# A change to a kernel

A Trainium2 kernel in raw Bass. Each change is traced through the code before it is run; then its result is given, and at the end why.

## The inputs

From the reference program:

~~~python
D_MODEL = 2048
BATCH = 1
SEQ = 256
DEPTH = 1
N_MIXERS = 2
N_META = 16
CONV_WIDTH = 31
HEAD_DIM = 64
N_HEADS = D_MODEL // HEAD_DIM
N_KV_HEADS = N_HEADS // 8
GROUP = N_HEADS // N_KV_HEADS
WINDOW = 128
BLOCK = 128
N_BUCKETS = 32
MAX_DISTANCE = 128
D_FF = ((8 * D_MODEL + 3 * 256 - 1) // (3 * 256)) * 256
QKV_WIDTH = (N_HEADS + 2 * N_KV_HEADS) * HEAD_DIM
RMS_EPS = 1e-6
LN_EPS = 1e-5
NEG_INF = -1e30
CHUNK = 64
FOX_HEADS = 8
FOX_HEAD_DIM = 128
FOX_WIDTH = FOX_HEADS * FOX_HEAD_DIM
Q_BLOCK = 128
FORGET_BIAS_INIT = 3.0
POOL_WINDOWS = (2, 4, 8, 16)
POOL_GROUPS = len(POOL_WINDOWS)
POOL_WIDTH = 1024
POOL_GROUP_DIM = POOL_WIDTH // POOL_GROUPS
N_BRANCHES = 2
IN_SPLITS = (
    FOX_WIDTH,
    2 * FOX_WIDTH,
    3 * FOX_WIDTH,
    3 * FOX_WIDTH + FOX_HEADS,
    3 * FOX_WIDTH + FOX_HEADS + POOL_WIDTH,
)
IN_COLS = 3 * FOX_WIDTH + FOX_HEADS + POOL_WIDTH + N_BRANCHES * D_MODEL
PEER_HEADS = 8
PEER_KEYS = 128
PEER_EXPERTS = PEER_KEYS * PEER_KEYS
def setup_inputs(seed=0):
    out = dict(first_inputs(seed))
    for name, value in second_inputs(seed + 1).items():
        if name != "x":
            out[name + "_2"] = value
    return out
def setup_inputs(seed=0):
    import zlib
    import numpy as np
    out = dict(_drawn_inputs(seed))
    spreads = {}
    factors = {'norm_ffn_post': 3.568,
     'norm1_g_2': 5.072,
     'q_norm_g_2': 8.0,
     'k_norm_g_2': 22.011,
     'pool_scale_2': 17.574,
     'norm2_g_2': 30.344}
    for name, (base, spread) in spreads.items():
        noise = np.random.default_rng([zlib.crc32(name.encode()), seed]).standard_normal(out[name].shape)
        drawn = base * np.exp(spread * noise) if base else spread * noise
        out[name] = jnp.asarray(drawn.astype(out[name].dtype))
    for name, factor in factors.items():
        out[name] = (out[name] * factor).astype(out[name].dtype)
    return out
~~~

## The kernel

This version passes the check below. Parts that the changes do not touch are left out, as marked.

~~~python
from contextlib import ExitStack, contextmanager
import numpy as np
import concourse.bass as bass
from concourse import mybir
D = 2048
T, META = 256, 16
TT = T // 128
KT = D // 128
L = META + T
FF = 5632
TAPS = 31
HEADS, HD = 8, 128
POOL_W = 1024
POOL_WINDOWS = (2, 4, 8, 16)
PADP = 16
PH, TOPK, NKEYS = 8, 16, 128
# ... lines 17 to 22 stand in the diff
          ("merge", 48), ("w_out_2", 16), ("query", 16)]
NPANELS = sum(n for _, n in PANELS)
COLUMNS = [("g_mix", KT), ("b_a", KT), ("b_g", KT), ("w_dw", KT * TAPS), ("b_dw", KT), ("ln_g", KT),
           ("ln_b", KT), ("g_ffn", KT), ("g_norm1", KT), ("g_q", 1), ("g_k", 1), ("pool_scale", 8)]
COL = {}
for _name, _n in COLUMNS:
    COL[_name] = sum(n for _, n in COLUMNS[:len(COL)])
NCOLS = sum(n for _, n in COLUMNS)
# ... lines 31 to 33 left out
def per_round(**signals):
    full, empty = signals.pop("full", {}), signals.pop("empty", {})
    out = dict(signals)
    out.update({f"full{b}": k for b, k in full.items()})
    out.update({f"empty{b}": k for b, k in empty.items()})
    if "used" in out:
        out["split"] = out["hi"] = out["used"]
        out["quad"] = out["used"] // 4
    return out
def each(banks, k=1):
    return {b: k for b in banks}
PER_ROUND = {
# ... lines 46 to 52 stand in the diff
    "qk": per_round(used=4, full=each((0, 1, 2)), empty=each(range(4))),
    "forget": per_round(z_step=2, z_ln=1, logf=1, full=each((6, 7)), empty=each((6, 7))),
    "qknorm": per_round(qsq=1, root=1, qkn=1, full=each((6, 7)), empty=each((6, 7))),
    "v": per_round(used=4, full={4: 1}, empty=each((4, 5))),
    "cum": per_round(lfb=1, full={6: 1}, empty={6: 1}),
# ... lines 58 to 99 left out
class Counts:
    def __init__(self):
        self.base, self.low = {}, {}
    def after(self, key, k):
        base = self.base.get(key, 0)
        assert isinstance(base, int) or self.low.get(key, 0) + k > 0, (key, k)
        return base + k
    @contextmanager
    def rounds(self, engine, stage, times=1, **own):
        per = {**PER_ROUND[stage], **own}
        start, low = dict(self.base), dict(self.low)
        if times == 1:
            yield 0
            start, low = self.base, self.low
        else:
            with engine.Fori(0, times) as i:
                self.base = {**start, **{key: start.get(key, 0) + i * k for key, k in per.items()}}
                yield i
        self.base = {**start, **{key: start.get(key, 0) + times * k for key, k in per.items()}}
        self.low = {**low, **{key: low.get(key, 0) + times * k for key, k in per.items()}}
    def past(self, stage, times=1):
        for key, k in PER_ROUND[stage].items():
            self.base[key] = self.base.get(key, 0) + times * k
            self.low[key] = self.low.get(key, 0) + times * k
def wait(engine, semaphore, value):
    if not (isinstance(value, int) and value <= 0):
        engine.wait_ge(semaphore, value)
def two_layers(nc, stream, dense_u, columns, x, meta, b_out, g_mix_post, g_ffn_post, g_norm2, w_forget,
# ... lines 128 to 130 left out
    K = 1024
    at = (nc.sbuf_base + 63) // 64 * 64
    names = set()
    def place(name, shape, offset, dt=f32):
        assert name not in names
        names.add(name)
        return nc.alloc_sbuf_tensor_at(name, shape, dt, offset=offset)
    def keep(name, shape, dt=f32):
        nonlocal at
        t = place(name, shape, at, dt)
        at += (int(np.prod(shape[1:])) * 4 + 63) // 64 * 64
        return t
    before_cols = at
    cols = keep("s_cols", [128, NCOLS])
    before_ident = at
    ident = keep("s_ident", [128, 128])
    before_ones = at
    ones = keep("s_ones", [128, 128])
    tri_ones = keep("s_tri_ones", [128, 2 * 128])
    causal = keep("s_causal", [128, 128])
    before_group = at
    group_sb = keep("s_group_w", [128, 4, 2, 256])
    before_wf = at
    wf_raw = keep("s_wf_raw", [128, KT, HEADS])
# ... lines 155 to 161 stand in the diff
    den = keep("s_den", [128, TT * HEADS])
    inv_count = keep("s_inv_count", [128, 16])
    inv_count_i = keep("s_inv_count_i", [128, 16], mybir.dt.int32)
    xres = keep("s_xres", [128, TT, D])
    ring0 = at
    raw = [keep(f"s_raw{i}", [128, 2048]) for i in range(4)]
    w_hi = [keep(f"s_w_hi{i}", [128, 2048], f32r) for i in range(2)]
    w_lo = [keep(f"s_w_lo{i}", [128, 2048], f32r) for i in range(2)]
    a_hi = keep("s_a_hi", [128, KT, L], f32r)
    a_lo = keep("s_a_lo", [128, KT, L], f32r)
    S = at
# ... lines 173 to 175 left out
    meta_sb = place("s_meta", [META, D], S + 16 * K)
    cvg = place("s_cvg", [128, 4, TAPS - 1 + L], S + 0)
    cacc = place("s_cacc", [128, 2, T], S + 5 * K)
    sig = place("s_sig", [128, 4, L], S + 9 * K)
    cvo = place("s_cvo", [128, KT, T], S + 16 * K)
# ... lines 181 to 186 stand in the diff
    yrow = place("s_yrow", [128, TT, D], S + 0)
    gained = place("s_gained", [128, TT, D], S + 32 * K)
    sg = place("s_sg", [128, 2, T], S + 32 * K)
    hf = place("s_hf", [128, 4, T], S + 34 * K)
    h_hi = place("s_h_hi", [128, 4, T], S + 38 * K, f32r)
    h_lo = place("s_h_lo", [128, 4, T], S + 42 * K, f32r)
    qk = place("s_qk", [128, 2 * HEADS, T], S + 0)
    vrow = place("s_vrow", [128, TT, HEADS * HD], S + 16 * K)
    pin = place("s_pin", [128, 8, PADP + T], S + 24 * K)
# ... lines 196 to 216 left out
    NU, NV, NW, NH, BATCH, LAG = 4, 8, 4, 4, 4, 4
    ROUTES, GROUPS = TT * PH, TOPK // BATCH
# ... lines 219 to 267 left out
    with ExitStack() as ctx:
        bank = [ctx.enter_context(nc.psum_tensor(f"bank{b}", [128, 512], f32)) for b in range(8)]
        def sem(name):
            return ctx.enter_context(nc.semaphore(name))
        raw_loaded = [sem(f"raw_loaded{i}") for i in range(4)]
        hi_ready = sem("hi_ready")
        split_ready = sem("split_ready")
        xs_late_ready = sem("xs_late_ready")
        panel_used = sem("panel_used")
        bank_full = [sem(f"bank_full{b}") for b in range(8)]
        bank_empty = [sem(f"bank_empty{b}") for b in range(8)]
        dve_passed = sem("dve_passed")
        dve_step = sem("dve_step")
        pool_step = sem("pool_step")
# ... lines 282 to 284 left out
        const_ready, stat_clear = sem("const_ready"), sem("stat_clear")
        evac_hi = sem("evac_hi")
        ssq_ready = sem("ssq_ready")
        ms_ready = sem("ms_ready")
        root_ready = sem("root_ready")
        rstd_ready = sem("rstd_ready")
# ... lines 291 to 298 stand in the diff
        hhi_ready, hlo_ready = sem("hhi_ready"), sem("hlo_ready")
        wfhi_ready, wflo_ready = sem("wfhi_ready"), sem("wflo_ready")
        counts_ready = sem("counts_ready")
        z_step, z_ln, logf_ready = sem("z_step"), sem("z_ln"), sem("logf_ready")
# ... lines 303 to 324 left out
        def _(sp):
# ... lines 326 to 328 left out
            sp.dma_start(cols[:, :], columns).then_inc(cols_loaded, 16)
            for s in range(4):
                sp.dma_start(raw[s][:, :], stream[s]).then_inc(raw_loaded[s], 16)
            panels = stream.rearrange("(q s) p n -> q s p n", s=4)
            with sp.Fori(1, NPANELS // 4) as q:
                for s in range(4):
                    sp.wait_ge(panel_used, q * 4 + (s - 4 + 1 + 1))
                    sp.dma_start(raw[s][:, :], panels[bass.ds(q, 1), s].rearrange("a p n -> (a p) n"))\
                        .then_inc(raw_loaded[s], 16)
            for d in range(2 * DENSE):
                if d == DENSE:
                    sp.wait_ge(panel_used, NPANELS + 1 + DENSE)
                    sp.dma_start(xn_late[:, :], put_by[0]).then_inc(xn_back, 16)
                    sp.dma_start(xres_late[:, :], put_by[1]).then_inc(xres_back, 16)
                sp.wait_ge(panel_used, NPANELS + 1 + d + 1 - (2 if d >= 2 else 4))
                src = dense_u[d] if d < DENSE else expert_v[(d - DENSE) * NKEYS:(d - DENSE + 1) * NKEYS, :]
                sp.dma_start(raw[d % 2][:, :], src).then_inc(raw_loaded[d % 2], 16)
            for t in range(TT):
                for c in range(4):
                    sp.wait_ge(out_ready, 4 * t + c + 1)
                    part = slice(c * 512, (c + 1) * 512)
                    sp.dma_start(out[t * 128:(t + 1) * 128, part], out_row[:, t, part]).then_inc(stored, 16)
            sp.wait_ge(stored, 16 * 4 * TT)
        @block.gpsimd
        def _(pool):
            n = Counts()
            pool.memset(ident[:, :], 0.0).then_inc(pool_step, 1)
            pool.memset(ones[:, :], 1.0).then_inc(pool_step, 1)
# ... lines 357 to 364 stand in the diff
            pool.affine_select(out=tri_ones[:, :], in_=tri_ones[:, :], compare_op=ALU.is_ge, fill=0.0,
                               base=0, pattern=[[1, 256]], channel_multiplier=-1).then_inc(const_ready, 1)
            pool.affine_select(out=causal[:, :], in_=causal[:, :], compare_op=ALU.is_ge, fill=MASKED,
                               base=0, pattern=[[-1, 128]], channel_multiplier=1).then_inc(const_ready, 1)
            for row, src in ((bout_row, b_out), (gmix_row, g_mix_post), (gffn_row, g_ffn_post)):
# ... lines 370 to 372 left out
            pool.dma_start(group_sb[:, :, :, :], group_w).then_inc(small_loaded, 16)
            def step(ins):
                ins.then_inc(pool_step, 1)
                n.base["pool_step"] += 1
# ... lines 377 to 383 stand in the diff
            link(pool.memset(pin[:, :, 0:PADP], 0.0))
            for g, w in enumerate(POOL_WINDOWS):
                src, s = pin[:, 2 * g:2 * g + 2, :], 1
# ... lines 387 to 392 left out
                early = slice(PADP, PADP + w - 1)
                late = slice(PADP + w - 1, PADP + T)
                some = mixed[:, 2 * g:2 * g + 2, :]
                step(pool.tensor_scalar(some[:, :, w - 1:], src[:, :, late], 1.0 / w, None, ALU.mult))
# ... lines 397 to 403 stand in the diff
            pool.wait_ge(xn_ready, TT)
            pool.dma_start(put_by[0], xn[:, 1, :]).then_inc(late_stored, 16)
            pool.dma_start(put_by[1], xres[:, 1, :]).then_inc(late_stored, 16)
            pool.wait_ge(panel_used, NPANELS + 1)
            def gather_u(k):
# ... lines 409 to 412 left out
                wait(pool, dot_ready, k + 1 - NU)
# ... lines 414 to 416 left out
            def gather_v(k):
# ... lines 418 to 425 left out
                wait(pool, v_used, (k - NV) // 4 + 1)
# ... lines 427 to 435 left out
        def _(act):
            n = Counts()
            def col(name, k):
                return cols[:, COL[name] + k:COL[name] + k + 1]
            def split_hi(c):
                s = (c + 1) % 4
                act.wait_ge(raw_loaded[s], n.after("quad", (c + 1) // 4 + 1) * 16)
                act.wait_ge(panel_used, n.after("used", c))
                act.activation(w_hi[s % 2][:, :], raw[s][:, :], ACT.Copy).then_inc(hi_ready, 1)
# ... lines 445 to 450 left out
            def root(k, width=TT):
                act.wait_ge(ms_ready, n.after("ms", k))
                act.activation(stat[:, 4:4 + width], stat[:, 4:4 + width], ACT.Sqrt).then_inc(root_ready, 1)
# ... lines 454 to 466 left out
            with n.rounds(act, "norm0"):
                act.wait_ge(stat_clear, 1)
# ... lines 469 to 477 left out
                act.wait_ge(rstd_ready, n.after("rstd", 1))
                act.activation(xs0[:, 0, :], xres[:, 0, :], ACT.Copy, scale=stat[:, 4:5]).then_inc(xs_ready, 1)
                act.activation(meta_sb[:, :], meta_sb[:, :], ACT.Copy, scale=stat[0:META, 6:7]).then_inc(xs_ready, 1)
                act.wait_ge(cols_loaded, 16)
                for t, b in ACT_BANKS:
                    act.wait_ge(bank_full[4 * t + b], n.after(f"full{4 * t + b}", 1))
                    for q in range(4):
                        k = 4 * b + q
# ... lines 486 to 515 stand in the diff
                root(1)
                sums_of_squares(xres, xs, (res_ready, "res"))
                root(2)
                act.wait_ge(rstd_ready, n.after("rstd", 1))
# ... lines 520 to 525 left out
            with n.rounds(act, "ffn", FF // 512):
                for blk in range(2):
# ... lines 528 to 530 left out
                    for j in range(2):
# ... lines 532 to 535 left out
                        else:
                            act.wait_ge(panel_used, n.after("used", c0 + 2))
# ... lines 538 to 540 left out
                    for j in range(2):
                        b = c0 + 2 + j
                        act.wait_ge(bank_empty[b], n.after(f"empty{b}", 1))
                        act.activation(h_hi[:, 2 * blk + j, :], hf[:, 2 * blk + j, :], ACT.Copy).then_inc(hhi_ready, 1)
# ... lines 545 to 715 left out
            def spreads(g):
                act.wait_ge(hid_ready, g + 1)
                wait(act, v_used, g + 1 - NW)
                for s in range(4):
                    for q in range(4):
                        own = slice(q * Q, (q + 1) * Q)
                        ins = act.activation(spread[g % NW][s * Q:(s + 1) * Q, q, :], ident[own, own], ACT.Copy,
                                             scale=hid[g % NH][own, s:s + 1])
# ... lines 724 to 734 left out
            def one_keys(f):
# ... lines 736 to 739 left out
                for token in range(4 * f, 4 * f + 4):
                    ins = act.activation(one_key[:, token % 8 * NKEYS:(token % 8 + 1) * NKEYS], iota_f[:, :], ACT.Abs, scale=-1.0,
                                         bias=slots_t[t][:, SLOTS + token % 128:SLOTS + token % 128 + 1])
                ins.then_inc(distance_ready, 1)
                four = one_key[:, f % 2 * 4 * NKEYS:(f % 2 + 1) * 4 * NKEYS]
# ... lines 745 to 764 left out
        def _(dve):
            n = Counts()
            def col(name, k):
                return cols[:, COL[name] + k:COL[name] + k + 1]
            def step(ins):
                ins.then_inc(dve_step, 1)
                n.base["dve_step"] = n.base.get("dve_step", 0) + 1
            def settled(back=0):
                dve.wait_ge(dve_step, n.base["dve_step"] - back)
            def link(ins):
                step(ins)
                settled()
            def split_lo(c):
                s = (c + 1) % 4
                dve.wait_ge(hi_ready, n.after("hi", c + 1))
                dve.tensor_tensor(w_lo[s % 2][:, :], raw[s][:, :], w_hi[s % 2][:, :].bitcast(f32), ALU.subtract)\
                    .then_inc(split_ready, 1)
# ... lines 782 to 785 left out
            def inverse(k, width=TT):
                dve.wait_ge(root_ready, n.after("root", k))
                dve.reciprocal(stat[:, 4:4 + width], stat[:, 4:4 + width]).then_inc(rstd_ready, 1)
            def transposed_lo(gain, offset):
                for t in range(TT):
                    for b in range(4):
                        dve.wait_ge(evac_hi, n.after("evac", 4 * t + b + 1))
                        if not gain:
                            four = slice(4 * b, 4 * b + 4), slice(t * 128, (t + 1) * 128)
# ... lines 795 to 797 left out
                        for q in range(4):
                            k = 4 * b + q
                            where = slice(offset + t * 128, offset + (t + 1) * 128)
                            ins = dve.scalar_tensor_tensor(
# ... lines 802 to 808 stand in the diff
            with n.rounds(dve, "norm0"):
                mean_square(1, 3)
                inverse(1, 3)
                dve.wait_ge(rstd_ready, n.after("rstd", 1))
                dve.tensor_scalar(xs0[:, 1, :], xres[:, 1, :], stat[:, 5:6], None, ALU.mult).then_inc(xs_late_ready, 1)
# ... lines 814 to 819 left out
                dve.wait_ge(panel_used, n.after("used", 1))
                gains = cols[:, COL["g_mix"]:COL["g_mix"] + KT].unsqueeze(2).to_broadcast([128, KT, META])
                dve.tensor_tensor(a_f[:, :, 0:META], bank[0][:, 0:KT * META].rearrange("p (k m) -> p k m", k=KT), gains,
                                  ALU.mult).then_inc(bank_empty[0], 1)
                link(dve.memset(cvg[:, :, 0:TAPS - 1], 0.0))
# ... lines 825 to 888 stand in the diff
                    step(dve.tensor_tensor(gained[:, t, :], yrow[:, t, :], row[:, :], ALU.mult))
                dve.wait_ge(root_ready, n.after("root", 1))
                link(dve.reciprocal(stat[:, 4:4 + TT], stat[:, 4:4 + TT]))
                for t in range(TT):
                    dve.scalar_tensor_tensor(xres[:, t, :], gained[:, t, :], stat[:, 4 + t:5 + t], xres[:, t, :],
                                             ALU.mult, ALU.add).then_inc(res_ready, 1)
# ... lines 895 to 901 left out
            with n.rounds(dve, "ffn", FF // 512):
                for blk in range(2):
# ... lines 904 to 906 left out
                    for j in range(2):
# ... lines 908 to 911 left out
                        else:
                            dve.wait_ge(panel_used, n.after("used", c0 + 4))
                        dve.tensor_tensor(hf[:, f, :], sg[:, j, :], bank[b][:, 0:T], ALU.mult).then_inc(bank_empty[b], 1)
                        dve.wait_ge(hhi_ready, n.after("hhi", f + 1))
                        dve.tensor_tensor(h_lo[:, f, :], hf[:, f, :], h_hi[:, f, :].bitcast(f32), ALU.subtract).then_inc(hlo_ready, 1)
                for c in range(8, 12):
                    split_lo(c)
                for b in range(8):
                    t, c = (1, b) if b < 4 else (0, b - 4)
                    if b == 7:
                        dve.wait_ge(panel_used, n.after("used", 12))
# ... lines 923 to 948 left out
            def head_norm(g, c):
                with n.rounds(dve, "qknorm"):
# ... lines 951 to 958 left out
                    four = qk[:, 4 * g:4 * g + 4, :]
# ... lines 960 to 1159 left out
            def dot(k):
# ... lines 1161 to 1166 left out
                dve.tensor_tensor_reduce(out=product_out[:, :], in0=u_slot[k % NU][:, :], in1=xn_late[:, :] if t else xn[:, 0, :],
                                         scale=1.0, scalar=0.0, op0=ALU.mult, op1=ALU.add,
                                         accum_out=adot[g % NH][:, s:s + 1]).then_inc(dot_ready, 1)
            def one_keys_2(m):
# ... lines 1171 to 1174 left out
                first = 8 * m % 128
# ... lines 1176 to 1180 left out
            def gated(group):
# ... lines 1182 to 1186 left out
                some = ha[:, :, 16 * group:16 * (group + 1)]
# ... lines 1188 to 1213 left out
            for half in range(2):
                some = slice(half * 8, (half + 1) * 8)
# ... lines 1216 to 1250 left out
        def _(pe):
            n = Counts()
            def into(b, k):
                wait(pe, bank_empty[b], n.after(f"empty{b}", k))
            def panel(c):
                pe.wait_ge(split_ready, n.after("split", c))
# ... lines 1257 to 1261 left out
            def transposes(src, ready, key):
                for t in range(TT):
                    pe.wait_ge(ready, n.after(key, t + 1))
# ... lines 1265 to 1270 left out
            def feature_major(banks, tokens, c0, panels, kper, k, only=None, ready=None):
                width = len(banks) * 128
                for c in only or range(panels):
                    s = panel(c0 + c)
                    for j, b in enumerate(banks):
                        for kk in range(kper):
# ... lines 1277 to 1279 left out
                            if ready and j == 0 and kt % 4 == 0:
                                pe.wait_ge(bank_empty[4 + kt // 4], ready[kt // 4])
                            where = slice(kk * width + j * 128, kk * width + (j + 1) * 128)
                            right = tokens(kt)
                            ins = product(bank[b][:, 0:right[0].shape[-1]], (w_hi[s][:, where], w_lo[s][:, where]), right,
                                          kt == 0, kt == panels * kper - 1)
                        if j == len(banks) - 1:
                            ins.then_inc(panel_used, 1)
                        elif c == panels - 1:
# ... lines 1289 to 1302 stand in the diff
                        if t == TT - 1:
                            ins.then_inc(panel_used, 1)
                        elif c == 3:
                            ins.then_inc(bank_full[b], 1)
# ... lines 1307 to 1309 left out
            with n.rounds(pe, "norm0"):
                for t, ready in ((0, xs_ready), (1, xs_late_ready)):
                    pe.wait_ge(ready, 1)
# ... lines 1313 to 1317 left out
                pe.wait_ge(xs_ready, n.after("xs", 2))
                into(0, 1)
                for k in range(KT):
                    ins = pe.transpose(bank[0][:, k * META:(k + 1) * META], meta_sb[:, k * 128:(k + 1) * 128], ident[0:META, 0:META])
# ... lines 1322 to 1350 stand in the diff
            with n.rounds(pe, "ffn", FF // 512):
                for blk in range(2):
                    feature_major((4 * blk, 4 * blk + 1), tokens, 4 * blk, 2, 8, 0, ready=None if blk else ready)
                    feature_major((4 * blk + 2, 4 * blk + 3), tokens, 4 * blk + 2, 2, 8, 0)
                for f in range(4):
# ... lines 1356 to 1367 left out
                    ins.then_inc(panel_used, 1)
            with n.rounds(pe, "post"):
                transposes(xs, xs_ready, "xs")
            ready = [n.after(f"empty{b}", 0) for b in range(4, 8)]
# ... lines 1372 to 1398 left out
            def cumulative():
                with n.rounds(pe, "cum"):
                    pe.wait_ge(logf_ready, 1)
                    into(6, 0)
                    first, second = fg[:, 5, 0:HEADS], fg[:, 5, HEADS:2 * HEADS]
# ... lines 1404 to 1452 left out
            with n.rounds(pe, "gates_1"):
                for r in range(HEADS // 2):
                    with n.rounds(pe, "heads"):
                        for e in range(2):
# ... lines 1457 to 1460 left out
                            pe.transpose(bank[e][:, 256:384], lg1[:, h, 128:256], ident[:, :]).then_inc(bank_full[e], 1)
# ... lines 1462 to 1473 left out
            with n.rounds(pe, "merge", 3):
                with n.rounds(pe, "gates_0"):
                    first_four(0, 1, 2, 3)
                with n.rounds(pe, "gates_1"):
                    gates_1()
                with n.rounds(pe, "branches"):
# ... lines 1480 to 1486 stand in the diff
            def key_scores(two):
                with n.rounds(pe, "keys_6" if two % 2 else "keys_4"):
                    for t in range(TT):
                        b = 4 + (2 * two + t) % 4
                        into(b, 0)
# ... lines 1492 to 1505 left out
            def residual(t):
                for c in range(4):
                    part = slice(c * 512, (c + 1) * 512)
                    ins = pe.matmul(bank[4 * t + c][:, :], ident[:, :], xres_late[:, part] if t else xres[:, 0, part], start=True, stop=False)
                return ins
            def dense_u_panel(d):
# ... lines 1512 to 1518 left out
                ins.then_inc(panel_used, 1)
# ... lines 1520 to 1545 left out
            def adds(g):
                t, last = g // (PH * GROUPS), g == ROUTES * GROUPS - 1
# ... lines 1548 to 1587 left out
def laid_out(a):
# ... lines 1589 to 1596 left out
    w_in = a["conv_w_in"][0].reshape(KT, 128, 2, KT, 128).transpose(3, 2, 1, 0, 4)
    first = w_in.reshape(-1, 128, 2048)
    gate_up = np.stack([narrow(a["ffn_w_gate"][0]), narrow(a["ffn_w_up"][0])], 1)
    ffn = np.concatenate([gate_up.reshape(FF // 512, 8, 128, 2048), a["ffn_w_down"][0].reshape(FF // 512, 4, 128, 2048)], 1)
# ... lines 1601 to 1641 left out
~~~

## The check

Each version is built for the chip and then run in the instruction-level simulator with its race detector on. The run must end, and the outputs must be finite and agree with the reference within bounds. A version can fail by a data race, a semaphore race, a deadlock, NaN or inf, wrong values, a read of memory that it has not written, or a refusal by the build. The simulator fills memory that was never written with NaN and refuses most reads of bytes that still belong to an earlier tile. The race detector takes semaphore waits and drains, with what follows from them, as order. Queue order serves between TensorE's matmuls and transposes, except in the row-tile case below; on another engine it does not order a compute instruction's write after an earlier compute instruction's read, whatever the distance. It also counts as data races, when nothing orders them, two engines on one PSUM bank and 32-partition quadrant, reads included; two matmuls from different row tiles of one tiling mode into one bank and quadrant; and two Pool instructions in which different Q7 cores both read or both write the same 16 partitions, the cores being counted from each operand's start partition. A wait on an engine's compute instruction covers its earlier compute instructions. Most reads of SBUF or PSUM bytes last written under another tensor's name are refused, padding included.

## Change 1, to the kernel above

~~~diff
--- before.py
+++ after.py
@@ -17,6 +17,7 @@
 SLOTS = PH * TOPK
 DENSE = 32
 RMS_EPS, LN_EPS = 1e-6, 1e-5
+DIAG = 14
 LOWEST = -3.0e38
 MASKED = -1.0e30
 PANELS = [("w_in", 32), ("w_out", 16), ("ffn", 132), ("qk", 16), ("pin", 8), ("v", 8),
@@ -46,7 +47,8 @@
     "norm0": dict(per_round(ssq=1, ms=1, root=1, rstd=1, xs=2, full=each(BANKS8),
                             empty={**each(BANKS8), 0: 2}), used=1),
     "w_in": dict(per_round(used=8, conv=4, empty=each(BANKS8)), split=0, hi=0),
-    "ln": per_round(split=1, hi=1, dev=4, dev_sq=4, root=1, ln=4, silu=KT // 4, silu_hi=4, act=4, full=each((0, 1)), empty=each((0, 1))),
+    "first_panel": per_round(split=1, hi=1),
+    "ln": per_round(root=1, ln=7, silu=7, silu_hi=7, act=7, full=each((0, 1)), empty=each((0, 1))),
     "w_out": per_round(used=4, full={0: 1}, empty=each((0, 1))),
     "post": per_round(ssq=2, ms=2, root=2, rstd=1, xs=TT, res=TT, evac=8, full=each(BANKS8), empty=each(BANKS8)),
     "ffn": per_round(used=12, hhi=4, hlo=4, full={**each((0, 2, 4, 6), 2), **each((1, 3, 5))}, empty=each(BANKS8, 2)),
@@ -155,7 +157,7 @@
     wf_hi = keep("s_wf_hi", [128, KT, HEADS], f32r)
     wf_lo = keep("s_wf_lo", [128, KT, HEADS], f32r)
     fb = keep("s_forget_bias", [128, HEADS])
-    stat = keep("s_stat", [128, 8])
+    stat = keep("s_stat", [128, 16])
     fg = keep("s_forget", [128, 6, TT * HEADS])
     cq = keep("s_cq", [128, TT * HEADS])
     negmax = keep("s_negmax", [128, TT * HEADS])
@@ -181,6 +183,12 @@
     sq = place("s_sq", [128, KT, T], S + 32 * K)
     mean = place("s_mean", [128, T], S + 48 * K)
     rstd = place("s_rstd", [128, T], S + 49 * K)
+    shift = place("s_shift", [128, T], S + 74 * K)
+    mean_sq = place("s_mean_sq", [128, T], S + 75 * K)
+    xsum = place("s_xsum", [128, T], S + 76 * K)
+    a_lo_at = S - (KT * L * 4 + 63) // 64 * 64
+    halves = place("s_halves", [128, 4, T], a_lo_at)
+    diag = place("s_diag", [128, DIAG, 128], a_lo_at + 5 * K)
     bout_row = place("s_bout_row", [128, D], S + 50 * K)
     gmix_row = place("s_gmix_row", [128, D], S + 58 * K)
     gffn_row = place("s_gffn_row", [128, D], S + 66 * K)
@@ -291,8 +299,10 @@
         xs_ready = sem("xs_ready")
         res_ready = sem("res_ready")
         conv_ready = sem("conv_ready")
-        dev_ready = sem("dev_ready")
-        dev_sq_ready = sem("dev_sq_ready")
+        sample_ready, sample_full, shift_ready = sem("sample_ready"), sem("sample_full"), sem("shift_ready")
+        shifted_ready, square_ready = sem("shifted_ready"), sem("square_ready")
+        sum_ready, square_sum_ready = sem("sum_ready"), sem("square_sum_ready")
+        diag_ready, taps_full = sem("diag_ready"), sem("taps_full")
         ln_ready = sem("ln_ready")
         silu_ready, silu_hi = sem("silu_ready"), sem("silu_hi")
         act_ready = sem("act_ready")
@@ -357,8 +367,7 @@
             pool.memset(tri_ones[:, :], 1.0).then_inc(pool_step, 1)
             pool.memset(causal[:, :], 0.0).then_inc(pool_step, 1)
             pool.iota(inv_count_i[:, :], pattern=[[1, 16]], base=1, channel_multiplier=0).then_inc(pool_step, 1)
-            pool.memset(a_lo[:, :, T:L].bitcast(f32), 0.0).then_inc(pool_step, 1)
-            n.base["pool_step"] = 6
+            n.base["pool_step"] = 5
             pool.wait_ge(pool_step, n.base["pool_step"])
             pool.affine_select(out=ident[:, :], in_=ident[:, :], compare_op=ALU.not_equal, fill=1.0,
                                base=0, pattern=[[-1, 128]], channel_multiplier=1).then_inc(const_ready, 1)
@@ -377,7 +386,30 @@
             def link(ins):
                 step(ins)
                 pool.wait_ge(pool_step, n.base["pool_step"])
-            for stage, times in (("norm0", 1), ("w_in", 4), ("ln", 1), ("w_out", 4), ("post", 2), ("ffn", FF // 512), ("qk", 4), ("forget", 1), ("pin", 2)):
+            pool.wait_ge(conv_ready, 8)
+            link(pool.tensor_tensor(sq[:, 0:4, :], cvo[:, 0:4, :], cvo[:, 4:8, :], ALU.add))
+            link(pool.tensor_tensor(sq[:, 0:2, :], sq[:, 0:2, :], sq[:, 2:4, :], ALU.add))
+            pool.tensor_tensor(xsum[:, :], sq[:, 0, :], sq[:, 1, :], ALU.add).then_inc(sample_ready, 1)
+            pool.wait_ge(shift_ready, 1)
+            pool.wait_ge(conv_ready, 12)
+            for g in range(3):
+                four = cvo[:, 4 * g:4 * g + 4, :]
+                pool.tensor_tensor(four, four, shift[:, :].unsqueeze(1).to_broadcast([128, 4, T]), ALU.subtract)\
+                    .then_inc(shifted_ready, 1)
+            pool.wait_ge(shifted_ready, 3)
+            link(pool.tensor_tensor(halves[:, :, :], cvo[:, 0:4, :], cvo[:, 4:8, :], ALU.add))
+            link(pool.tensor_tensor(halves[:, :, :], halves[:, :, :], cvo[:, 8:12, :], ALU.add))
+            link(pool.tensor_tensor(halves[:, 0:2, :], halves[:, 0:2, :], halves[:, 2:4, :], ALU.add))
+            pool.tensor_tensor(xsum[:, :], halves[:, 0, :], halves[:, 1, :], ALU.add).then_inc(sum_ready, 1)
+            pool.wait_ge(square_ready, 3)
+            link(pool.tensor_tensor(sq[:, 0:4, :], sq[:, 0:4, :], sq[:, 4:8, :], ALU.add))
+            link(pool.tensor_tensor(sq[:, 0:4, :], sq[:, 0:4, :], sq[:, 8:12, :], ALU.add))
+            link(pool.tensor_tensor(sq[:, 0:2, :], sq[:, 0:2, :], sq[:, 2:4, :], ALU.add))
+            pool.tensor_tensor(sq[:, 0, :], sq[:, 0, :], sq[:, 1, :], ALU.add).then_inc(square_sum_ready, 1)
+            for c in range(2):
+                pool.wait_ge(hi_ready, c + 1)
+                pool.tensor_tensor(w_lo[c][:, :], raw[c][:, :], w_hi[c][:, :].bitcast(f32), ALU.subtract).then_inc(split_ready, 1)
+            for stage, times in (("norm0", 1), ("w_in", 4), ("first_panel", 1), ("ln", 1), ("w_out", 4), ("post", 2), ("ffn", FF // 512), ("qk", 4), ("forget", 1), ("pin", 2)):
                 n.past(stage, times)
             pool.wait_ge(counts_ready, 1)
             pool.wait_ge(bank_empty[3], n.after("empty3", 0))
@@ -397,7 +429,7 @@
                 link(pool.tensor_tensor(some[:, :, 0:w - 1], src[:, :, early],
                                         inv_count[:, 0:w - 1].unsqueeze(1).to_broadcast([128, 2, w - 1]), ALU.mult))
                 pool.tensor_tensor(some, some, own[:, :, PADP:], ALU.subtract).then_inc(mixed_ready, 1)
-            pool.wait_ge(act_ready, 4 + 4)
+            pool.wait_ge(act_ready, 7 + 4)
             pool.dma_start(g2_row[:, :], g_norm2.partition_broadcast(128)).then_inc(late_loaded, 16)
             pool.dma_start(keys_sb[:, :, :], keys).then_inc(late_loaded, 16)
             pool.iota(iota_i[:, :], pattern=[[1, NKEYS]], base=0, channel_multiplier=0).then_inc(iota_ready, 1)
@@ -486,30 +518,56 @@
                         ins = act.activation(a_f[:, k, META + t * 128:META + (t + 1) * 128],
                                              bank[4 * t + b][:, q * 128:(q + 1) * 128], ACT.Copy, scale=col("g_mix", k))
                     ins.then_inc(bank_empty[4 * t + b], 1)
-            with n.rounds(act, "w_in", 4) as i:
+            def gate_sigmoid(i, j):
+                wait(act, bank_empty[2 * j], n.after(f"empty{2 * j}", 0))
+                act.wait_ge(panel_used, n.after("used", 2 * j + 2))
+                bias = cols[:, bass.ds(i * 4 + (COL["b_g"] + j), 1)] if not isinstance(i, int) else col("b_g", 4 * i + j)
+                act.activation(sig[:, j, :], bank[2 * j + 1][:, 0:L], ACT.Sigmoid, bias=bias).then_inc(bank_empty[2 * j + 1], 1)
+            def conv_squared(k):
+                act.wait_ge(conv_ready, k + 1)
+                act.activation(sq[:, k, :], cvo[:, k, :], ACT.Square).then_inc(square_ready, 1)
+            with n.rounds(act, "w_in", 3) as i:
                 for j in range(4):
-                    wait(act, bank_empty[2 * j], n.after(f"empty{2 * j}", 0))
-                    act.wait_ge(panel_used, n.after("used", 2 * j + 2))
-                    act.activation(sig[:, j, :], bank[2 * j + 1][:, 0:L], ACT.Sigmoid,
-                                   bias=cols[:, bass.ds(i * 4 + (COL["b_g"] + j), 1)]).then_inc(bank_empty[2 * j + 1], 1)
+                    gate_sigmoid(i, j)
+            act.wait_ge(sample_full, 1)
+            act.activation(shift[:, :], bank[2][:, 0:T], ACT.Copy, scale=2.0 / D).then_inc(shift_ready, 1)
+            with n.rounds(act, "w_in") as _:
+                gate_sigmoid(3, 0)
+                for g in range(3):
+                    act.wait_ge(shifted_ready, g + 1)
+                    act.activation(sq[:, 4 * g:4 * g + 4, :], cvo[:, 4 * g:4 * g + 4, :], ACT.Square).then_inc(square_ready, 1)
+                for m in range(DIAG):
+                    ins = act.activation(diag[:, m, :], ident[:, :], ACT.Copy, scale=col("w_dw", 15 * TAPS + TAPS - DIAG + m))
+                ins.then_inc(diag_ready, 1)
+                gate_sigmoid(3, 1)
+                gate_sigmoid(3, 2)
+                conv_squared(12)
+                gate_sigmoid(3, 3)
+                conv_squared(13)
             split_hi(-1)
+            conv_squared(14)
+            split_hi(0)
+            act.activation(stat[:, 10:11], stat[:, 10:11], ACT.Sqrt)
+            conv_squared(15)
+            n.past("first_panel")
             with n.rounds(act, "ln"):
-                for g in range(4):
-                    act.wait_ge(dev_ready, n.after("dev", g + 1))
-                    act.activation(sq[:, 4 * g:4 * g + 4, :], cvo[:, 4 * g:4 * g + 4, :], ACT.Square)\
-                        .then_inc(dev_sq_ready, 1)
                 act.wait_ge(bank_empty[1], n.after("empty1", 1))
-                act.activation(rstd[:, :], rstd[:, :], ACT.Sqrt).then_inc(root_ready, 1)
-                for g in range(4):
-                    act.wait_ge(ln_ready, n.after("ln", g + 1))
-                    for k in range(4 * g, 4 * g + 4):
+                act.activation(rstd[:, :], rstd[:, :], ACT.Sqrt, bias=stat[:, 9:10]).then_inc(root_ready, 1)
+                for m in range(7):
+                    some = slice(m, m + 1) if m < 4 else slice(4 * (m - 3), 4 * (m - 2))
+                    act.wait_ge(ln_ready, n.after("ln", m + 1))
+                    for k in range(some.start, some.stop):
                         ins = act.activation(sq[:, k, :], cvo[:, k, :], ACT.Silu, scale=col("ln_g", k), bias=col("ln_b", k))
                     ins.then_inc(silu_ready, 1)
-                    act.wait_ge(silu_ready, n.after("silu", g + 1))
-                    act.activation(a_hi[:, 4 * g:4 * g + 4, 0:T], sq[:, 4 * g:4 * g + 4, :], ACT.Copy).then_inc(silu_hi, 1)
-            with n.rounds(act, "w_out", 4):
-                for c in range(4):
-                    split_hi(c)
+                    act.wait_ge(silu_ready, n.after("silu", m + 1))
+                    act.activation(a_hi[:, some, 0:T], sq[:, some, :], ACT.Copy).then_inc(silu_hi, 1)
+                    if m == 4:
+                        split_hi(1)
+            for i in range(4):
+                with n.rounds(act, "w_out"):
+                    for c in range(4):
+                        if 4 * i + c > 1:
+                            split_hi(c)
             def post(last_bank, gain):
                 act.wait_ge(bank_empty[last_bank], n.after(f"empty{last_bank}", 0))
                 sums_of_squares(yrow, xs)
@@ -802,7 +860,10 @@
                                 a_lo[:, k, where], bank[4 * t + b][:, q * 128:(q + 1) * 128],
                                 col(gain, k), a_hi[:, k, where].bitcast(f32), ALU.mult, ALU.subtract)
                         ins.then_inc(bank_empty[4 * t + b], 1)
-            dve.memset(stat[:, :], 1.0).then_inc(stat_clear, 1)
+            dve.memset(stat[:, 8:9], RMS_EPS)
+            dve.memset(stat[:, 9:10], LN_EPS)
+            dve.memset(stat[:, 10:11], 1.0)
+            dve.memset(stat[:, 0:8], 1.0).then_inc(stat_clear, 1)
             dve.wait_ge(const_ready, 3)
             link(dve.tensor_copy(inv_count[:, :], inv_count_i[:, :]))
             dve.reciprocal(inv_count[:, :], inv_count[:, :]).then_inc(counts_ready, 1)
@@ -825,64 +886,105 @@
             def glu(i, j):
                 dve.wait_ge(panel_used, n.after("used", 2 * j + 2))
                 dve.wait_ge(bank_empty[2 * j + 1], n.after(f"empty{2 * j + 1}", 1))
-                dve.scalar_tensor_tensor(cvg[:, j, TAPS - 1:], bank[2 * j][:, 0:L],
-                                         cols[:, bass.ds(i * 4 + (COL["b_a"] + j), 1)], sig[:, j, :],
+                dve.scalar_tensor_tensor(cvg[:, j, TAPS - 1:], bank[2 * j][:, 0:L], feature("b_a", i, j, 1, 0), sig[:, j, :],
                                          ALU.add, ALU.mult).then_inc(bank_empty[2 * j], 1)
+            def feature(name, i, j, per, k):
+                first = COL[name] + j * per + k
+                return cols[:, first + 4 * per * i:first + 4 * per * i + 1] if isinstance(i, int) else cols[:, bass.ds(i * (4 * per) + first, 1)]
             def conv(i, j):
                 dve.wait_ge(bank_empty[2 * j], n.after(f"empty{2 * j}", 1))
-                for tap in range(TAPS):
-                    w = cols[:, bass.ds(i * (4 * TAPS) + (COL["w_dw"] + j * TAPS + tap), 1)]
+                last = isinstance(i, int)
+                shared = last and j == 3
+                for tap in range(TAPS - DIAG if shared else TAPS):
+                    w = feature("w_dw", i, j, TAPS, tap)
                     u = cvg[:, j, META + tap:META + tap + T]
                     acc = cacc[:, tap % 2, :]
                     if tap == 0:
-                        step(dve.tensor_scalar(acc, u, w, cols[:, bass.ds(i * 4 + (COL["b_dw"] + j), 1)], ALU.mult, ALU.add))
+                        step(dve.tensor_scalar(acc, u, w, feature("b_dw", i, j, 1, 0), ALU.mult, ALU.add))
                         continue
                     if tap == 1:
-                        step(dve.tensor_scalar(acc, u, w, None, ALU.mult))
+                        step(dve.scalar_tensor_tensor(acc, u, w, shift[:, :], ALU.mult, ALU.subtract) if last else
+                             dve.tensor_scalar(acc, u, w, None, ALU.mult))
                         continue
                     settled(1)
                     step(dve.scalar_tensor_tensor(acc, u, w, acc, ALU.mult, ALU.add))
                 settled()
-                dve.tensor_tensor(cvo[:, bass.ds(i * 4 + j, 1), :].rearrange("p a t -> p (a t)"), cacc[:, 0, :], cacc[:, 1, :],
-                                  ALU.add).then_inc(conv_ready, 1)
+                tile = cvo[:, 4 * i + j, :] if last else cvo[:, bass.ds(i * 4 + j, 1), :].rearrange("p a t -> p (a t)")
+                if shared:
+                    link(dve.tensor_tensor(cacc[:, 0, :], cacc[:, 0, :], cacc[:, 1, :], ALU.add))
+                    dve.wait_ge(taps_full, 1)
+                    dve.tensor_tensor(tile, bank[2][:, 0:T], cacc[:, 0, :], ALU.add).then_inc(conv_ready, 1)
+                else:
+                    dve.tensor_tensor(tile, cacc[:, 0, :], cacc[:, 1, :], ALU.add).then_inc(conv_ready, 1)
                 dve.wait_ge(conv_ready, n.after("conv", j + 1))
-            with n.rounds(dve, "w_in", 4, dve_step=4 * TAPS) as i:
+            with n.rounds(dve, "w_in", 3, dve_step=4 * TAPS) as i:
                 for j in range(4):
                     glu(i, j)
                     conv(i, j)
-            dve.wait_ge(hi_ready, 1)
-            dve.tensor_tensor(w_lo[0][:, :], raw[0][:, :], w_hi[0][:, :].bitcast(f32), ALU.subtract).then_inc(split_ready, 1)
+            with n.rounds(dve, "w_in") as _:
+                dve.wait_ge(shift_ready, 1)
+                for j in range(4):
+                    glu(3, j)
+                    conv(3, j)
+            n.past("first_panel")
+            def centred(some):
+                these = cvo[:, some, :]
+                dve.tensor_tensor(these, these, mean[:, :].unsqueeze(1).to_broadcast([128, some.stop - some.start, T]), ALU.subtract)\
+                    .then_inc(dve_step, 1)
+                n.base["dve_step"] += 1
+            def scaled(some):
+                these = cvo[:, some, :]
+                dve.tensor_tensor(these, these, rstd[:, :].unsqueeze(1).to_broadcast([128, some.stop - some.start, T]), ALU.mult)\
+                    .then_inc(ln_ready, 1)
+            def silu_lo(m):
+                some = slice(m, m + 1) if m < 4 else slice(4 * (m - 3), 4 * (m - 2))
+                dve.wait_ge(silu_hi, n.after("silu_hi", m + 1))
+                dve.tensor_tensor(a_lo[:, some, 0:T], sq[:, some, :], a_hi[:, some, 0:T].bitcast(f32), ALU.subtract).then_inc(act_ready, 1)
             with n.rounds(dve, "ln"):
                 dve.wait_ge(bank_full[0], n.after("full0", 1))
                 dve.tensor_scalar(mean[:, :], bank[0][:, 0:T], 1.0 / D, None, ALU.mult).then_inc(bank_empty[0], 1)
                 dve.wait_ge(bank_empty[0], n.after("empty0", 1))
-                for g in range(4):
-                    four = cvo[:, 4 * g:4 * g + 4, :]
-                    dve.tensor_tensor(four, four, mean[:, :].unsqueeze(1).to_broadcast([128, 4, T]), ALU.subtract)\
-                        .then_inc(dev_ready, 1)
+                link(dve.tensor_tensor(mean_sq[:, :], mean[:, :], mean[:, :], ALU.mult))
                 dve.wait_ge(bank_full[1], n.after("full1", 1))
-                dve.tensor_scalar(rstd[:, :], bank[1][:, 0:T], 1.0 / D, LN_EPS, ALU.mult, ALU.add).then_inc(bank_empty[1], 1)
+                dve.scalar_tensor_tensor(rstd[:, :], bank[1][:, 0:T], 1.0 / D, mean_sq[:, :], ALU.mult, ALU.subtract)\
+                    .then_inc(bank_empty[1], 1)
+                centred(slice(0, 2))
                 dve.wait_ge(root_ready, n.after("root", 1))
                 link(dve.reciprocal(rstd[:, :], rstd[:, :]))
-                for g in range(4):
-                    four = cvo[:, 4 * g:4 * g + 4, :]
-                    dve.tensor_tensor(four, four, rstd[:, :].unsqueeze(1).to_broadcast([128, 4, T]), ALU.mult)\
-                        .then_inc(ln_ready, 1)
-                for g in range(4):
-                    dve.wait_ge(silu_hi, n.after("silu_hi", g + 1))
-                    dve.tensor_tensor(a_lo[:, 4 * g:4 * g + 4, 0:T], sq[:, 4 * g:4 * g + 4, :],
-                                      a_hi[:, 4 * g:4 * g + 4, 0:T].bitcast(f32), ALU.subtract).then_inc(act_ready, 1)
+                for k in range(4):
+                    if k == 2:
+                        centred(slice(2, 4))
+                        settled()
+                    scaled(slice(k, k + 1))
+                for g in range(1, 4):
+                    centred(slice(4 * g, 4 * g + 4))
+                    if g == 1:
+                        silu_lo(0)
+                        silu_lo(1)
+                    if g == 2:
+                        silu_lo(4)
+                        split_lo(1)
+                    if g == 3:
+                        silu_lo(5)
+                    settled()
+                    scaled(slice(4 * g, 4 * g + 4))
+                    if g == 1:
+                        silu_lo(2)
+                        silu_lo(3)
+                silu_lo(6)
             dve.wait_ge(rows_loaded, 48)
-            with n.rounds(dve, "w_out", 4) as i:
-                for c in range(4):
-                    split_lo(c)
-                for t in range(TT):
-                    if t == 0:
-                        dve.wait_ge(bank_full[0], n.after("full0", 1))
-                    else:
-                        dve.wait_ge(panel_used, n.after("used", 4))
-                    dve.tensor_tensor(yrow[:, t, bass.ds(i * 512, 512)], bank[t][:, :], bout_row[:, bass.ds(i * 512, 512)],
-                                      ALU.add).then_inc(bank_empty[t], 1)
+            for i in range(4):
+                with n.rounds(dve, "w_out"):
+                    for c in range(4):
+                        if 4 * i + c > 1:
+                            split_lo(c)
+                    for t in range(TT):
+                        if t == 0:
+                            dve.wait_ge(bank_full[0], n.after("full0", 1))
+                        else:
+                            dve.wait_ge(panel_used, n.after("used", 4))
+                        part = slice(i * 512, (i + 1) * 512)
+                        dve.tensor_tensor(yrow[:, t, part], bank[t][:, :], bout_row[:, part], ALU.add).then_inc(bank_empty[t], 1)
             def post(row, gain):
                 mean_square(1)
                 for t in range(TT):
@@ -1289,14 +1391,14 @@
                             ins.then_inc(bank_full[b], 1)
             def token_major(banks, only=range(4), ready=None):
                 for c in only:
-                    if ready:
-                        ready(c)
                     s = panel(c)
                     for t, b in enumerate(banks):
                         for kk in range(4):
                             kt = c * 4 + kk
                             if kt == 0:
                                 into(b, 0)
+                            if ready and t == 0:
+                                ready(c, kk)
                             tile, where = slice(t * 128, (t + 1) * 128), slice(kk * 512, (kk + 1) * 512)
                             ins = product(bank[b][:, :], (a_hi[:, kt, tile], a_lo[:, kt, tile]),
                                           (w_hi[s][:, where], w_lo[s][:, where]), kt == 0, kt == KT - 1)
@@ -1322,29 +1424,60 @@
                 ins.then_inc(panel_used, 1)
             for b in range(8):
                 into(b, 0)
-            with n.rounds(pe, "w_in", 4):
+            def w_in_panels(last):
                 for c in range(8):
                     pe.wait_ge(raw_loaded[c % 4], n.after("quad", c // 4 + 1) * 16)
+                    if last and c == 2:
+                        pe.wait_ge(shift_ready, 1)
                     into(c, 0)
                     for k in range(KT):
                         ins = pe.matmul(bank[c][:, 0:L], raw[c % 4][:, k * 128:(k + 1) * 128], a_f[:, k, :],
                                         start=k == 0, stop=k == KT - 1)
                     ins.then_inc(panel_used, 1)
+            with n.rounds(pe, "w_in", 3):
+                w_in_panels(False)
+            pe.wait_ge(sample_ready, 1)
+            into(2, 0)
+            pe.matmul(bank[2][:, 0:T], ones[:, :], xsum[:, :], start=True, stop=True).then_inc(sample_full, 1)
+            with n.rounds(pe, "w_in"):
+                w_in_panels(True)
+            n.past("first_panel")
             with n.rounds(pe, "ln"):
                 into(0, 0)
-                for k in range(KT):
-                    if k in (0, KT - 1):
-                        pe.wait_ge(conv_ready, KT - (k == 0))
-                    ins = pe.matmul(bank[0][:, 0:T], ones[:, :], cvo[:, k, :], start=k == 0, stop=k == KT - 1)
+                into(1, 0)
+                def total(k):
+                    if k == 11:
+                        pe.wait_ge(sum_ready, 1)
+                    else:
+                        pe.wait_ge(conv_ready, k + 1)
+                    return pe.matmul(bank[0][:, 0:T], ones[:, :], xsum[:, :] if k == 11 else cvo[:, k, :], start=k == 11, stop=k == KT - 1)
+                def square_total(k):
+                    if k == 11:
+                        pe.wait_ge(square_sum_ready, 1)
+                    else:
+                        pe.wait_ge(square_ready, k - 8)
+                    return pe.matmul(bank[1][:, 0:T], ones[:, :], sq[:, 0 if k == 11 else k, :], start=k == 11, stop=k == KT - 1)
+                for k in (11, 12, 13):
+                    total(k)
+                    square_total(k)
+                pe.wait_ge(diag_ready, 1)
+                pe.wait_ge(bank_empty[6], n.after("empty6", 0))
+                into(2, 0)
+                for m in range(DIAG):
+                    first = META + TAPS - DIAG + m
+                    ins = pe.matmul(bank[2][:, 0:T], diag[:, m, :], cvg[:, 3, first:first + T], start=m == 0, stop=m == DIAG - 1)
+                ins.then_inc(taps_full, 1)
+                for k in (14, 15):
+                    ins, ins_2 = total(k), square_total(k)
                 ins.then_inc(bank_full[0], 1)
-                into(1, 0)
-                for k in range(KT):
-                    if k % 4 == 0:
-                        pe.wait_ge(dev_sq_ready, n.after("dev_sq", k // 4 + 1))
-                    ins = pe.matmul(bank[1][:, 0:T], ones[:, :], sq[:, k, :], start=k == 0, stop=k == KT - 1)
-                ins.then_inc(bank_full[1], 1)
+                ins_2.then_inc(bank_full[1], 1)
+            def ln_tiles(c, kk):
+                if c == 0:
+                    pe.wait_ge(act_ready, kk + 1)
+                elif kk == 0:
+                    pe.wait_ge(act_ready, 4 + c)
             with n.rounds(pe, "w_out", 4):
-                token_major((0, 1), ready=lambda c: pe.wait_ge(act_ready, c + 1))
+                token_major((0, 1), ready=ln_tiles)
             with n.rounds(pe, "post"):
                 transposes(xs, xs_ready, "xs")
             ready = [n.after(f"empty{b}", 0) for b in range(4, 8)]
@@ -1480,7 +1613,7 @@
                     branches()
             n.past("merged")
             with n.rounds(pe, "w_out_2", 4):
-                token_major((0, 1), ready=lambda c: pe.wait_ge(act_ready, 4 + c + 1))
+                token_major((0, 1), ready=lambda c, kk: kk or pe.wait_ge(act_ready, 7 + c + 1))
             with n.rounds(pe, "post_2"):
                 transposes(xn, xn_ready, "xn")
             ready = [n.after(f"empty{b}", 0) for b in range(4, 8)]
~~~

### Trace

1. The hunks, in order.
   - `DIAG = 14`. PER_ROUND gains "first_panel" (split=1, hi=1), and "ln" becomes ln=silu=act=7.
   - `stat` grows from 8 to 16 columns.
   - `shift`, `mean_sq` and `xsum` are placed at S+74K to S+77K; `halves` and `diag` are placed on a_lo's bytes.
   - Eight new semaphores are added. Pool's a_lo memset goes.
   - Pool gets a sample sum, the shift subtraction, two sum trees and two weight splits into `w_lo[0]` and `w_lo[1]`.
   - ACT gets the shift, squares, diagonals and early `split_hi(0)` and `split_hi(1)`.
   - DVE gets a shifted last round, 17 taps for tile 15, and an interleaved ln with `split_lo(1)`.
   - PE gets the sample matmul, diagonal taps in bank 2 and combined sums in banks 0 and 1. The act_ready thresholds move to 7.

2. Space. `stat` is 32 or 64 bytes, both padded to 64, so S does not move. Kept bytes: 2560+512+512+1024+512+8192+1536+64+64+384+320 = 15680, plus xres 16384, raw 32768, w 32768, a 34816, giving 132416. S+77K is then 211264 past `sbuf_base`, against about 208 KiB usable, leaving about 1,500 bytes beyond alignment. `halves` takes 0 to 4K and `diag` 5K to 12K of it.

3. Does anything need the removed memset of `a_lo[:, :, T:L]`? The printed reads and writes of a_lo use 0:T or 128-wide tiles inside it. The definitions of `a_f` and `tokens` are left out, so no fault can be shown here.

4. Sample and shift. Pool waits `conv_ready` 8 (rounds 0 and 1), sums tiles 0 to 7 with links, and raises `sample_ready`. PE waits `into(2, 0)`: empty2 = 1+3 = 4, raised by glu(2,1). ACT scales by 2/D, the mean of 1024 features. PE's last-round panel c=2 waits `shift_ready`, so bank 2 is not overwritten while ACT reads. Pool's second write of `xsum` follows its own `shift_ready` wait, which covers the matmul's read.

5. Last conv round. Tap 1 is `u*w - shift`, once per tile, after DVE's `shift_ready` wait. Tile 15 runs taps 0 to 16; PE runs 17 to 30 with `first = META + 17 + m` and the column `15*TAPS + 17 + m`. PE waits `bank_empty[6]` at 1+4 = 5, raised by glu(3,3), and `into(2, 0)` at 5, raised by glu(3,1). The Fori rounds take 4*31 steps each, matching `dve_step=4 * TAPS`. The counts agree.

6. Can the `taps_full` wait deadlock? Before the taps PE needs `conv_ready` 14, `sum_ready`, `square_sum_ready`, `square_ready` 5 and `diag_ready`. ACT's square of tile 13 needs `conv_ready` 14 only. DVE gives 14 before conv(3,3), so there is no cycle.

7. Sums. `square_ready` is 3 after the groups, then 4, 5, 6, 7 for tiles 12 to 15; PE waits `k - 8`, the same numbers. Bank 0 and bank 1 each hold one open group. Variance is E[x²] minus mean² on shifted data, with LN_EPS as the Sqrt bias from `stat[:, 9:10]`; the `stat_clear` increment on the last memset covers that column.

8. ln overwrites. `centred` writes cvo after `bank_full[0]` and `[1]`, which follow Pool's, ACT's and PE's reads. `silu_lo` writes a_lo over halves and diag after the same waits. act_ready runs 1 to 7 for silu_lo(0) to (6); PE waits kk+1 for c=0, then 5, 6, 7. These hold.

9. Early splits on ACT. `split_hi(-1)` and `split_hi(0)` give `hi_ready` 1 and 2, with `panel_used` 32 and 33. `split_hi(1)`, at m == 4, waits `panel_used` 34, which is PE's first w_out panel. That panel needs act_ready 4, and DVE raises it in g == 1 with no wait on later ACT work. No deadlock.

10. Who increments `split_ready`? Pool: `for c in range(2): pool.wait_ge(hi_ready, c + 1)`, then the subtract into `w_lo[c]` with `.then_inc(split_ready, 1)`. DVE: `split_lo(1)` waits `n.after("hi", 2)` = 3, then writes `w_lo[0]` and increments. PE: `pe.wait_ge(split_ready, n.after("split", c))` with base 1, so panel 0 waits 1, panel 1 waits 2, panel 2 waits 3.

11. Is Pool's second increment ordered before DVE's? DVE's follows `hi_ready` 3, which follows ACT's wait on `panel_used` 34, which follows PE's panel 0, which waited only `split_ready` 1, Pool's first. DVE's other waits in "ln" are `bank_full[0]` and `[1]`, `root_ready` and `silu_hi`. Their chains reach Pool through `sum_ready` and `square_sum_ready`, both raised before the two splits. `rows_loaded` comes later. ACT waits on nothing from Pool after `shifted_ready`. Nothing makes DVE's increment wait for Pool's second split.

12. So with Pool held up between its two splits, the counter can go 1 (Pool, c=0), then 2 (DVE's `split_lo(1)`). PE's wait for 2, meant for `w_lo[1]`, passes on the DVE increment while Pool may not have written `w_lo[1]`. The Trainium skill's overview of the architecture states that engines run their own streams in parallel and synchronize only through semaphores, so Pool's earlier likely timing gives no order. Does another line guard `w_lo[1]`? Panel 1's other printed wait is act_ready 5, from DVE's `silu_lo(4)`, which does not wait on Pool. The race stays open.

13. Remaining places. ACT and DVE skip panels 0 to 1 by `4 * i + c > 1`, and later counts run on from 3. The w_out_2 waits of 7+c+1 match 7 earlier increments. Pool's late wait 7+4 matches as well.

14. Weighing. Values, space and deadlock checks close on the printed lines. The open fault is `split_ready`, incremented by Pool and by DVE without order between Pool's second and DVE's first, so PE's wait for 2 can be met by either. In a usual timing the numbers would be right, but the race detector works from order. The expected report is a semaphore race; the unordered read of `w_lo[1]` is its data side and ranks second.

Verdict before the run: it fails with a semaphore race (chance of passing: 15 in 100).

### Result

The version failed with a semaphore race.

~~~text
SemaphoreRace: DVE (I-7750) increments semaphore 105:split_ready from 2 to 3 and is not ordered after PE (I-11376)'s wait for it >= 2, which can be met by Pool (I-481) (incremented it to 2) and also by this update: on hardware the wait may pass after either.
~~~

## Trying a fix

Steps 10 to 12 found this fault: DVE (I-7750) is `split_lo(1)`, raising `split_ready` from 2 to 3; Pool (I-481) is its second split, and PE (I-11376) waits for panel 1. DVE's increment must follow Pool's second, so DVE needs a wait for 2.

~~~diff
--- before.py
+++ after.py
@@ -964,4 +964,5 @@
                     if g == 2:
                         silu_lo(4)
+                        dve.wait_ge(split_ready, n.after("split", 1))
                         split_lo(1)
                     if g == 3:
~~~

On DVE `n.after("split", 1)` is 1 + 1 = 2, Pool's two increments. DVE's first increment then follows both increments that PE's wait counts, so that wait can no longer be met early, and `w_lo[1]` is written before panel 1. Pool's second split needs only `square_sum_ready`'s work and `hi_ready` 2, both independent of this point, so no cycle arises. The main risk is a second fault hidden behind the first, perhaps on left-out lines around a_lo. Chance of passing: 82 in 100.

The patched version produced NaN or inf.

~~~text
NonfiniteError: s_v3_134 has 608 nan elements, 0.927734375%
~~~

### A second try, on top of the first

The run shows the `split_ready` race gone; another fault, hidden behind it, now shows. The message counts 608 NaN in `s_v3_134`, so 65536 elements, and names no instruction; no printed line places that tensor. The sums, squares and tap ranges of the change recount correctly, so the one printed loss of a write is the removed `pool.memset(a_lo[:, :, T:L].bitcast(f32), 0.0)`. `silu_lo` writes only 0:T; `halves` and `diag` leave the tails of tiles 3 and 11 to 15 unwritten and fill the others under their own names. A left-out reader of T:L is likely, though 608 is not derived from it. A repair that is to leave all the tails zero must write them after `taps_full`, when `diag` is read, and before PE passes `split_ready`; at the old place at the start, those under `halves` and `diag` would be overwritten.

~~~diff
--- before.py
+++ after.py
@@ -407,4 +407,6 @@
             link(pool.tensor_tensor(sq[:, 0:2, :], sq[:, 0:2, :], sq[:, 2:4, :], ALU.add))
             pool.tensor_tensor(sq[:, 0, :], sq[:, 0, :], sq[:, 1, :], ALU.add).then_inc(square_sum_ready, 1)
+            pool.wait_ge(taps_full, 1)
+            link(pool.memset(a_lo[:, :, T:L].bitcast(f32), 0.0))
             for c in range(2):
                 pool.wait_ge(hi_ready, c + 1)
~~~

The tails become zero under the name of a_lo before PE's first w_out panel, and `link` keeps `pool_step` in count. `taps_full` needs only `square_sum_ready` and earlier work from Pool, so no cycle arises; the links on the square sums cover Pool's reads of `halves`. The weak point is the cause: no printed line ties `s_v3_134` to the tails, and the NaN may come from left-out code, so failure is likelier. Chance of passing: 14 in 100.

The patched version passed the check.

The run confirms that the pair of patches passes, not on a chip; neither the reader of T:L, guessed in left-out code, nor the 608 is explained. The first wait cures `split_ready`. In the second patch the wait for `taps_full` is needed where the memset stands, because seven tails lie under `diag`, which PE reads until then; three more lie under `halves`. The two splits after it now wait as well, though they touch neither tensor. That the tails must be written "before PE passes `split_ready`" is not shown, since their reader is not printed.

## Why change 1 failed

The deciding rule is the race detector's: an increment that a wait did not count is safe when it is ordered after that wait or after the increments that the wait counted. Before the change DVE made every printed increment of `split_ready`, in its own order, so no second engine could meet a wait of PE's. The added wait gives the second kind of order.

The second fault probably falls under the check's rule that memory never written holds NaN. That rule can concern only the tails of tiles 3 and 11 to 15; the other ten were last written under the names of `halves` and `diag`, and the check refuses most reads of bytes last written under another tensor's name. Before the change Pool's memset gave `a_lo[:, :, T:L]` its zeros. The runs bear out that the missing write matters: NaN with the `split_ready` wait alone, and a pass once the zeros were back. That a left-out line reads those bytes is likely, not shown, and the added `taps_full` wait was not tested apart from the memset.

The Trainium skill's architecture overview says engines run in parallel and synchronize only through semaphores, so a chip with a late Pool could let PE read `w_lo[1]` before its new low part is written. No version was run on a chip.

The trace in hindsight. Steps 10 to 12 decided the first fault, and their finding holds. Step 3 met the second one and left it open, since the definitions are left out.

False details:
- Step 1, "Eight new semaphores": there are nine, from `sample_ready` to `taps_full`.
- Step 3, "128-wide tiles inside it": `transposed_lo` adds an `offset` to its tiles of `a_lo`, and its calls are left out, so the printed lines do not show that they stay inside 0:T.
- Step 11, "DVE's other waits in "ln" are `bank_full[0]` and `[1]`, `root_ready` and `silu_hi`": `bank_empty[0]` and the `dve_step` waits stand there too. All are met by DVE's own increments, so the finding holds.
- Step 13, "skip panels 0 to 1": the skipped values are indices c = 0 and 1, whose splits serve panels 1 and 2.
- Step 14, "Values, space and deadlock checks close on the printed lines": step 3 had left the values in T:L open, and the first try ended in NaN.
- Step 14, "In a usual timing the numbers would be right": with the order on `split_ready` repaired, the run still gave NaN.

The data side in step 14, the read of `w_lo[1]`, is gone in the patched version, since only Pool can now meet the wait for 2.

To carry over. When part of a counted series of increments moves to another engine, check that the old engine's next increment is ordered after the new engine's last one, or after each wait that it could otherwise meet early. With neither order, the consumer's wait is open to both engines. When a change drops an initial write and its readers are out of sight, weigh that as a possible fault in the verdict.
